# A change to a kernel

A Trainium2 kernel in Tile for eight cores. Each change is traced through the code before it is run; then its result is given, and at the end why.

## The inputs

From the reference program:

~~~python
D_MODEL = 1024
BATCH = 1
SEQ = 256
DEPTH = 1
N_BRANCH = 4
BRANCH_W = D_MODEL // 4
POOL_WINDOWS = (2, 4, 8, 16)
POOL_GROUPS = len(POOL_WINDOWS)
POOL_GW = BRANCH_W // POOL_GROUPS
SG_HEADS = 4
SG_CHUNK = 128
SG_HD = BRANCH_W // SG_HEADS
CONV_WIDTH = 31
ATT_HEADS = 4
ATT_HD = BRANCH_W // ATT_HEADS
ATT_BLOCK = 128
COL_SIZES = (
    BRANCH_W,
    2 * BRANCH_W,
    2 * BRANCH_W,
    BRANCH_W,
    BRANCH_W,
    BRANCH_W,
    ATT_HEADS,
    N_BRANCH * D_MODEL,
)
COL_TOTAL = int(sum(COL_SIZES))
COL_SPLITS = tuple(int(i) for i in np.cumsum(COL_SIZES)[:-1])
N_EXPERTS = 64
TOP_K = 6
N_GROUPS = 8
TOPK_GROUPS = 4
EXPERT_FF = 256
SHARED_FF = 256
ROUTE_SCALE = 2.5
MOE_CHUNK = 128
EPS = 1e-6
N_MOD = 6
kernel_name = "hybrid_pool_sgmlp_conformer_fox_moe_adaln"
_drawn_inputs = setup_float32
def setup_float32(seed: int = 0) -> dict:
    key = jax.random.key(0)
    ks = jax.random.split(key, 32)
    f32 = jnp.float32
    n = lambda i, shape: jax.random.normal(ks[i], shape, dtype=f32)
    L, D, E = DEPTH, D_MODEL, N_EXPERTS
    return {
        "x": n(0, (BATCH, SEQ, D)),
        "c": n(1, (BATCH, D)),
        "w_in": n(2, (L, D, COL_TOTAL)) * D ** -0.5,
        "b_f": 3.0 + 0.5 * n(3, (L, ATT_HEADS)),
        "pool_w": n(4, (L, POOL_GROUPS, POOL_GW, POOL_GW)) * POOL_GW ** -0.5,
        "pool_scale": 1.0 + 0.1 * n(5, (L, BRANCH_W)),
        "sg_ln_g": 1.0 + 0.1 * n(6, (L, BRANCH_W)),
        "sg_ln_b": 0.02 * n(7, (L, BRANCH_W)),
        "sg_w": n(8, (L, SG_HEADS, SG_CHUNK, SG_CHUNK)) * (0.5 * SG_CHUNK ** -0.5),
        "sg_b": 1.0 + 0.1 * n(9, (L, SG_HEADS, SG_CHUNK)),
        "conv_w": n(10, (L, CONV_WIDTH, BRANCH_W)) * CONV_WIDTH ** -0.5,
        "conv_b": 0.02 * n(11, (L, BRANCH_W)),
        "conv_ln_g": 1.0 + 0.1 * n(12, (L, BRANCH_W)),
        "conv_ln_b": 0.02 * n(13, (L, BRANCH_W)),
        "w_branch": n(14, (L, N_BRANCH, BRANCH_W, D)) * BRANCH_W ** -0.5,
        "w_out": n(15, (L, D, D)) * D ** -0.5,
        "mix_norm_g": 1.0 + 0.1 * n(16, (L, D)),
        "ffn_norm_g": 1.0 + 0.1 * n(17, (L, D)),
        "ada_w": n(18, (L, D, N_MOD * D)) * (0.5 * D ** -0.5),
        "ada_b": 0.02 * n(19, (L, N_MOD * D)),
        "router_w": n(20, (L, D, E)) * D ** -0.5,
        "router_bias": 0.01 * n(21, (L, E)),
        "exp_w1": n(22, (L, E, D, EXPERT_FF)) * D ** -0.5,
        "exp_w3": n(23, (L, E, D, EXPERT_FF)) * D ** -0.5,
        "exp_w2": n(24, (L, E, EXPERT_FF, D)) * EXPERT_FF ** -0.5,
        "shared_w1": n(25, (L, D, SHARED_FF)) * D ** -0.5,
        "shared_w3": n(26, (L, D, SHARED_FF)) * D ** -0.5,
        "shared_w2": n(27, (L, SHARED_FF, D)) * SHARED_FF ** -0.5,
        "final_norm_g": 1.0 + 0.1 * n(28, (D,)),
    }
def setup_float32(seed=0):
    import zlib
    import numpy as np
    out = dict(_drawn_inputs(seed))
    spreads = {}
    factors = {'sg_ln_g': 3.095, 'sg_ln_b': 26.535, 'conv_b': 3.527, 'conv_ln_b': 3.761}
    for name, (base, spread) in spreads.items():
        noise = np.random.default_rng([zlib.crc32(name.encode()), seed]).standard_normal(out[name].shape)
        drawn = base * np.exp(spread * noise) if base else spread * noise
        out[name] = __import__('jax').numpy.asarray(drawn.astype(out[name].dtype))
    for name, factor in factors.items():
        out[name] = (out[name] * factor).astype(out[name].dtype)
    return out
def setup_inputs():
    return {k: jnp.asarray(v).astype(jnp.bfloat16) for k, v in setup_float32(0).items()}
~~~

## The kernel

This version passes the check below. Parts that the changes do not touch are left out, as marked.

~~~python
from contextlib import ExitStack
import numpy as np
import ml_dtypes
import concourse.bass as bass
from concourse import mybir
A8 = ("core_a", "core_b", "hbm")
HEAD = ("core_a", "core_b")
BF = mybir.dt.bfloat16
F32 = mybir.dt.float32
ALU = mybir.AluOpType
AF = mybir.ActivationFunctionType
AX = mybir.AxisListType
EPS = 1e-6
CAP = 64
def input_shard_spec():
    return {
        "c": (None, A8),
        "ada_w": (None, A8, None),
        "sg_ln_g": (None, A8),
        "sg_ln_b": (None, A8),
        "sg_w": (None, HEAD, None, None),
        "sg_b": (None, HEAD, None),
# ... lines 23 to 34 left out
def _constants():
# ... lines 36 to 40 left out
    iota = np.broadcast_to(np.arange(64)[None, :], (128, 64))
# ... lines 42 to 46 left out
    for g, w in enumerate((2, 4, 8, 16)):
        P = ((t[:, None] > t[None, :] - w) & (t[:, None] <= t[None, :])).astype(np.float64)
        P = P / np.minimum(t + 1, w)[None, :]
# ... lines 50 to 53 left out
def kernel(tc, ins, outs):
    nc = tc.nc
    out = outs[0]
    G = [list(range(8))]
# ... lines 58 to 62 left out
    V, S, T, P, D = nc.vector, nc.scalar, nc.tensor, nc.gpsimd, nc.sync
    stack = ExitStack()
    with tc.sbuf_pool(name="sb", bufs=1) as sb, \
            tc.tile_pool(name="ps", bufs=4, space=bass.MemoryType.PSUM) as pp:
        early = stack.enter_context(tc.sbuf_pool(name="early", bufs=1))
        cnt = [0, 0]
        def tile(shape, dt=F32, name=None):
            cnt[0] += 1
            return sb.tile(shape, dt, name=name or f"t{cnt[0]}")
        def etile(shape, dt=F32, name=None):
            cnt[0] += 1
            return early.tile(shape, dt, name=name or f"t{cnt[0]}")
        def psum(shape, dt=F32, tag=None):
            if tag is None:
                cnt[1] += 1
                tag = ("ps", "acc")[cnt[1] % 2]
            return pp.tile(shape, dt, tag=tag, name=tag)
        Wall = tile([128, 8, 6144], BF, "w_all")
        W13 = Wall[:, :, 0:4096].rearrange("p e (k m f) -> p e k m f", k=8, m=2)
        W2 = Wall[:, :, 4096:6144].rearrange("p e (k f) -> p e k f", k=2)
        room = [7 * 6144 + 6144]
        def wview(n):
            room[0] -= n
            e, o = divmod(room[0], 6144)
            if o + n > 6144:
                room[0] = (e + 1) * 6144 - n
                raise ValueError((e, o, n))
            return Wall[:, e, o:o + n]
# ... lines 91 to 97 left out
        S.dma_start(out=cact_in[:], in_=ins["c"].rearrange("a p -> p a"))
# ... lines 99 to 102 left out
        D.dma_start(out=x_sb[:, 0, :], in_=xin[:, 0, :])
        D.dma_start(out=x_sb[:, 1, :], in_=xin[:, 1, :])
        D.dma_start(out=ada1[:, 0:1024], in_=ins["ada_w"][0, :, 0:1024])
        D.dma_start(out=ada1[:, 1024:2048], in_=ins["ada_w"][0, :, 1024:2048])
        cst = tile([128, 632], BF, "cst")
        D.dma_start(out=cst[:], in_=cst_d[:, :])
        ident, tri_s, tri_i, negm = (cst[:, 128 * i:128 * i + 128] for i in range(4))
        iota, d4 = cst[:, 512:576], cst[:, 576:608]
        ucode = cst[:, 608:632]
        vrow = etile([72, 128], BF, "vrow")
        S.dma_start(out=vrow[0:48, :], in_=ins["ada_b"][0].rearrange("(m j) -> m j", j=128))
        S.dma_start(out=vrow[48:56, :], in_=ins["mix_norm_g"][0].rearrange("(m j) -> m j", j=128))
        S.dma_start(out=vrow[56:64, :], in_=ins["ffn_norm_g"][0].rearrange("(m j) -> m j", j=128))
        S.dma_start(out=vrow[64:72, :], in_=ins["final_norm_g"].rearrange("(m j) -> m j", j=128))
# ... lines 117 to 122 left out
        D.dma_start(out=wT1[:, :, 0:32], in_=wi[:, :, bass.ds(pid * 32 + 768, 32)])
        D.dma_start(out=wT1[:, :, 32:64], in_=wi[:, :, bass.ds(pid * 32 + 1024, 32)])
        D.dma_start(out=wT1[:, :, 64:96], in_=wi[:, :, bass.ds(pid * 32 + 256, 32)])
        D.dma_start(out=wTM[:, :, 0:32], in_=wi[:, :, bass.ds(pid * 32 + 512, 32)])
        D.dma_start(out=wTM[:, :, 32:64], in_=wi[:, :, bass.ds(pid * 32, 32)])
        D.dma_start(out=wTM[:, :, 64:96], in_=wi[:, :, bass.ds(pid * 32 + 1792, 32)])
        D.dma_start(out=wT2[:, :, 0:64], in_=wi[:, :, bass.ds(hd * 64 + 1280, 64)])
        D.dma_start(out=wT2[:, :, 64:128], in_=wi[:, :, bass.ds(hd * 64 + 1536, 64)])
# ... lines 131 to 142 left out
        P.memset(mhalf[:], -0.5)
        def rsq(dst, src, eps=True):
            if eps:
                P.tensor_scalar(dst, src, EPS, None, ALU.add)
                src = dst
            P.tensor_tensor(dst, src, mhalf[:, 0:dst.shape[1]], ALU.pow)
# ... lines 149 to 161 left out
        wG = Wall[:, 5, 2048:6144].rearrange("p (k n c) -> p k n c", k=8, n=4)
        def load_gate(n):
            for k in range(0, 8, 4):
                D.dma_start(out=wG[:, k:k + 4, n, :], in_=wi[:, k:k + 4, bass.ds(pid * 128 + (2052 + 1024 * n), 128)])
# ... lines 166 to 168 left out
        D.dma_start(out=wb0[:], in_=ins["w_branch"][0, 0].rearrange("(g c) d -> c g d", g=4))
# ... lines 170 to 176 left out
        for n in range(3):
            pat = "(j q) d -> q j d" if n == 1 else "(q j) d -> q j d"
            D.dma_start(out=wb[:, n], in_=ins["w_branch"][0, n + 1].rearrange(pat, j=2))
        wo = etile([128, 8, 128], BF, "wo")
        D.dma_start(out=wo[:], in_=ins["w_out"][0].rearrange("(q j) d -> q j d", j=8))
        rw = tile([128, 8, 64], BF, "rw")
        D.dma_start(out=rw[:], in_=ins["router_w"][0].rearrange("(k p) e -> p k e", p=128))
        rbias = tile([128, 64], BF, "rbias")
        D.dma_start(out=rbias[:], in_=ins["router_bias"][:, :].to_broadcast([128, 64]))
        sw1 = tile([128, 8, 64], BF, "sw13")
        D.dma_start(out=sw1[:, :, 0:32], in_=ins["shared_w1"][0].rearrange("(k p) f -> p k f", p=128))
        D.dma_start(out=sw1[:, :, 32:64], in_=ins["shared_w3"][0].rearrange("(k p) f -> p k f", p=128))
        sw2 = tile([32, 1024], BF, "sw2")
        D.dma_start(out=sw2[:], in_=ins["shared_w2"][0])
        def load_pair(e0):
            for e in (e0, e0 + 1):
                for m, nm in enumerate(("exp_w1", "exp_w3")):
                    v = ins[nm][0, e].rearrange("(k p) f -> p k f", p=128)
                    for k in range(0, 8, 2):
                        D.dma_start(out=W13[:, e, k:k + 2, m, :], in_=v[:, k:k + 2])
            for h in range(2):
                for e in (e0, e0 + 1):
                    v = ins["exp_w2"][0, e].rearrange("(k p) f -> p k f", p=128)
                    for k in range(2):
                        D.dma_start(out=W2[:, e, k, 512 * h:512 * h + 512], in_=v[:, k, 512 * h:512 * h + 512])
        for e0 in (0, 2):
            load_pair(e0)
        e1_in = etile([128, 16], F32, "e1_in")
        e1_all = tile([128, 8, 16], F32, "e1_all")
        e1b_in = etile([128, 32], F32, "e1b_in")
        e1b_all = tile([128, 8, 32], F32, "e1b_all")
        gvs = etile([128, 2, 32], BF, "gvs")
        gv_all = tile([128, 8, 2, 32], BF, "gv_all")
        ysrc = [etile([32, 256], BF, f"ysrc{n}") for n in range(4)]
        ysrc[2] = etile([128, 2, 32], BF, "ysrc2t")
        yall = [tile([128, 2, 256], BF, f"yall{n}") for n in (0, 1)] + [tile([128, 8, 2, 32], BF, "yall2t"),
                                                                      tile([128, 2, 256], BF, "yall3")]
        mgT = tile([128, 256], BF, "mgT")
        mgT_all = tile([128, 8, 256], BF, "mgT_all")
        x2b = tile([128, 2, 128], BF, "x2b")
        x2all = tile([128, 8, 2, 128], BF, "x2all")
        ul = tile([128, 2, 65], F32, "ul")
        ul_all = tile([128, 8, 130], F32, "ul_all")
        frecv = [tile([128, 8, 128], BF, f"frecv{t}") for t in range(2)]
        x3b_t = [tile([128, 130], mybir.dt.uint16, f"x3b{t}") for t in range(2)]
        x3all_t = [tile([128, 8, 130], mybir.dt.uint16, f"x3all{t}") for t in range(2)]
        x3b, x3all = [t[:].bitcast(BF) for t in x3b_t], [t[:].bitcast(BF) for t in x3all_t]
        man = ExitStack()
        shared = [e1_all, e1b_all, gv_all, *yall, mgT_all, x2all, ul_all, *frecv, *x3all_t]
        with tc.collective(replica_groups=G, shared_outs=[t[:] for t in shared], sems=15) as cc:
            def bcast(sem, o, i, **kw):
                inc = cc.remote_dma_broadcast_einops(o, i, remote_sem=cc.sems[sem], **kw)
                cc.wait_inc(cc.sems[sem], inc, acquire=[o])
            E = mybir.EngineType
            man.enter_context(tc.manual_schedule(engines={E.PE, E.Activation, E.DVE, E.Pool}))
            def warm(n, tag="acc"):
                ps = psum([128, 512], F32, tag)
                for i in range(n):
                    T.matmul(ps[:], ones_b[:], wz[:], start=True, stop=True)
# ... lines 236 to 238 left out
            xrs = etile([128, 2], F32, "xrs")
            S.activation(c_act[:], cact_in[:], AF.Silu)
            warm(8)
            S.activation(xn[:, 0, :], x_sb[:, 0, :], AF.Square, scale=1.0 / 32, accum_out=xss[:, 0:1])
            V.scalar_tensor_tensor(xn[:, 1, :], x_sb[:, 1, :], 1.0 / 1024, x_sb[:, 1, :], ALU.mult, ALU.mult,
                                   accum_out=xss[:, 1:2])
# ... lines 245 to 388 left out
            for g in range(4):
                T.transpose(pps[:, g, :], pw[:, g, :], ident[0:64, 0:64])
            def gate_mm(n):
                ps = psum([128, 256], F32, "ps")
                for k in range(8):
                    T.matmul(ps[:], wG[:, k, n, :], hT[k][:], start=(k == 0), stop=(k == 7))
                return ps
            tgt = {}
            def gate_act(n, ps):
                tgt[n] = etile([128, 256], BF, f"tgt{n}")
                S.activation(tgt[n][:], ps[:], AF.Tanh, scale=0.5)
# ... lines 400 to 450 left out
            V.scalar_tensor_tensor(st_sb[:], so[:].rearrange("c (t s) -> c t s", t=2), smf[:, 0:1],
                                   rs_sb[:].unsqueeze(1).to_broadcast([32, 2, 128]), ALU.mult, ALU.add)
            V.tensor_tensor(ysrc[1][:], st_sb[:].rearrange("c t s -> c (t s)"), ug[:], ALU.mult)
            bcast(3, yall[1][:], ysrc[1][:], repeat="R (p j) f -> S (R p) j f", sizes={"j": 2})
# ... lines 455 to 458 left out
            wbf = etile([128, 2, 128], BF, "wbf")
            S.activation(wbf[:], fps[:], AF.Copy)
            gate_act(2, gate_mm(2))
            for t in range(2):
# ... lines 463 to 466 left out
            prod = {}
            def branch(n):
                bp = psum([128, 256], F32, "acc")
                for j in range(2):
                    w = wbf[:, j, :] if n == 0 else wb[:, n - 1, j, :]
                    y = yln if n == 2 else yall[n]
                    T.matmul(bp[:], w, y[:, j, :], start=(j == 0), stop=(j == 1))
                prod[n] = etile([128, 256], F32, f"prod{n}")
                V.scalar_tensor_tensor(prod[n][:], tgt[n][:], 1.0, bp[:], ALU.add, ALU.mult)
            branch(0)
            branch(3)
            ynp = psum([128, 2, 256], BF, "acc")
            yln = etile([128, 2, 256], BF, "yln")
            for j in range(2):
                for t in range(2):
                    T.transpose(ynp[:, j, 128 * t:128 * t + 128], yn[:, t, 128 * j:128 * j + 128], ident)
            for j in range(2):
                S.activation(yln[:, j, :], ynp[:, j, :], AF.Silu, scale=lnf[:, 0, j:j + 1], bias=lnf[:, 1, j:j + 1])
            V.tensor_tensor(prod[0][:], prod[0][:], prod[3][:], ALU.add)
            branch(1)
            V.tensor_tensor(prod[0][:], prod[0][:], prod[1][:], ALU.add)
            branch(2)
            V.tensor_tensor(mgT[:], prod[0][:], prod[2][:], ALU.add)
            bcast(6, mgT_all[:].rearrange("q j f -> q (j f)") if False else mgT_all[:], mgT[:],
                  repeat="R (p j) f -> S (R p) j f", sizes={"j": 8})
            m2 = tile([128, 4, 8], F32, "m2")
            V.tensor_reduce(m2[:].rearrange("p a b -> p (a b)"), e1b_all[:].rearrange("p r f -> p f r"), AX.X, ALU.add)
            V.tensor_tensor(m2[:].rearrange("p a b -> p (a b)"), m2[:].rearrange("p a b -> p (a b)"), vcol[:, 16:48], ALU.add)
            A2 = tile([128, 8], F32, "A2")
            V.scalar_tensor_tensor(A2[:], m2[:, 2, :], 1.0, vcol[:, 56:64], ALU.add, ALU.mult)
            B2 = m2[:, 1, :]
            own = tile([128, 4], F32, "own")
            V.tensor_scalar(own[:, 0:1], m2[:, 0, bass.ds(pid, 1)], 0.5, None, ALU.mult)
            V.tensor_copy(own[:, 1:2], m2[:, 3, bass.ds(pid, 1)])
            V.tensor_copy(own[:, 3:4], vcol[:, bass.ds(pid + 64, 1)])
            warm(4)
            gps = psum([128, 384], F32, "ps")
            for j, i in enumerate((0, 1, 3)):
                T.matmul(gps[:, 128 * j:128 * j + 128], own[:, i:i + 1].to_broadcast([128, 128]), ident_f[:], start=True, stop=True)
            GMF = tile([128, 3, 128], F32, "GMF")
            S.activation(GMF[:].rearrange("p a d -> p (a d)"), gps[:], AF.Copy)
            rwf = tile([128, 8, 64], F32, "rwf")
            S.activation(rwf[:], rw[:], AF.Copy)
            wos = tile([128, 8, 128], BF, "wos")
            P.tensor_tensor(wos[:, 5:8], wo[:, 5:8], GMF[:, 0, :].unsqueeze(1).to_broadcast([128, 3, 128]), ALU.mult)
            V.tensor_tensor(wos[:, 0:5], wo[:, 0:5], GMF[:, 0, :].unsqueeze(1).to_broadcast([128, 5, 128]), ALU.mult)
            V.tensor_copy(own[:, 2:3], A2[:, bass.ds(pid, 1)])
            rwA = tile([128, 64], F32, "rwA")
            V.tensor_scalar(rwA[:], rw[:, bass.ds(pid, 1), :].rearrange("p a e -> p (a e)"), own[:, 2:3], None, ALU.mult)
            onef = tile([128, 1], F32, "onef")
            V.memset(onef[:], 1.0)
            rb5 = tile([128, 64], F32, "rb5")
            V.tensor_scalar(rb5[:], rbias[:], 0.5, None, ALU.add)
            warm(4)
            mtp = psum([128, 256], F32, "acc")
            for k in range(8):
                T.matmul(mtp[:], wos[:, k, :], mgT_all[:, k, :], start=(k == 0), stop=(k == 7))
            mxp = psum([128, 256], F32, "acc")
            def mx_mm(t):
                for k in range(8):
                    T.matmul(mxp[:, 128 * t:128 * t + 128], mgT_all[:, k, 128 * t:128 * t + 128], wos[:, k, :],
                             start=(k == 0), stop=(k == 7))
# ... lines 529 to 531 left out
            xqT = tile([128, 256], F32, "xqT")
            S.activation(xqT[:], x2T[:], AF.Square, scale=1.0 / 32)
            up = psum([128, 2, 65], F32, "ps")
            for t in range(2):
                T.matmul(up[:, t, 0:64], x2T[:, 128 * t:128 * t + 128], rwA[:], start=True, stop=True)
            for t in range(2):
                T.matmul(up[:, t, 64:65], xqT[:, 128 * t:128 * t + 128], onef[:], start=True, stop=True)
            V.tensor_copy(ul[:], up[:])
            bcast(8, ul_all[:], ul[:].rearrange("p t e -> p (t e)"), repeat="R p f -> S p R f")
            mx_mm(1)
            x2s = tile([128, 2, 128], F32, "x2s")
            V.tensor_tensor(x2s[:].rearrange("p a d -> p (a d)"), mxp[:], xo[:].rearrange("p a d -> p (a d)"), ALU.add)
            V.tensor_copy(x2b[:], x2s[:])
            bcast(7, x2all[:], x2b[:], repeat="R p t f -> S p R t f")
            xq = tile([128, 128], F32, "xq")
            c0p = psum([128, 64], F32, "ps")
            for k in range(8):
                T.matmul(c0p[:], B2[:, k:k + 1].to_broadcast([128, 128]), rwf[:, k, :], start=(k == 0), stop=(k == 7))
            c0 = tile([128, 64], F32, "c0")
            V.tensor_copy(c0[:], c0p[:])
            warm(6)
            us = tile([128, 2, 65], F32, "us")
            rs2 = tile([128, 2], F32, "rs2")
            ulv = ul_all[:].rearrange("p r (t e) -> p t e r", t=2)
            ssj = tile([128, 8], F32, "ssj")
            for t in range(2):
                V.tensor_scalar(ssj[:], ulv[:, t, 64, :], EPS / 8, None, ALU.add, ALU.add, accum_out=rs2[:, t:t + 1])
            rsq(rs2[:], rs2[:], False)
            dg = tile([128, 2, 128], BF, "dg")
            for t in range(2):
                P.tensor_scalar(dg[:, t], ident, rs2[:, t:t + 1], None, ALU.mult)
            V.tensor_reduce(us[:, :, 0:64], ulv[:, :, 0:64, :], AX.X, ALU.add)
            sc = tile([128, 2, 64], F32, "sc")
            for t in range(2):
                V.scalar_tensor_tensor(sc[:, t, :], us[:, t, 0:64], rs2[:, t:t + 1], c0[:], ALU.mult, ALU.add)
            S.activation(sc[:], sc[:], AF.Tanh, scale=0.5)
            x2n = tile([128, 2, 8, 128], BF, "x2n")
            P.tensor_scalar(x2n[:, 0], x2all[:, :, 0, :], rs2[:, 0:1], None, ALU.mult)
            warm(8)
            h2T = [tile([128, 256], BF, f"h2T{k}") for k in range(8)]
            def h2_part(ks):
                for k in ks:
                    ps = psum([128, 256], F32, "ps")
                    for t in range(2):
                        T.matmul(ps[:, 128 * t:128 * t + 128], x2all[:, k, t, :], dg[:, t], start=True, stop=True)
                    S.activation(h2T[k][:], ps[:], AF.Identity, bias=B2[:, k:k + 1], scale=A2[:, k:k + 1])
                    warm(1)
            h2_part(range(8))
            sel = tile([128, 2, 64], F32, "sel")
            V.scalar_tensor_tensor(sel[:], sc[:], 0.5, rb5[:].unsqueeze(1).to_broadcast([128, 2, 64]), ALU.mult, ALU.add)
            selg = sel[:].rearrange("p t (g e) -> p (t g) e", e=8)
            h1, l1 = tile([128, 16, 4], F32, "h1"), tile([128, 16, 4], F32, "l1")
            V.tensor_tensor(h1[:], selg[:, :, 0:4], selg[:, :, 4:8], ALU.max)
            V.tensor_tensor(l1[:], selg[:, :, 0:4], selg[:, :, 4:8], ALU.min)
            h2, l2, n2 = tile([128, 16, 2], F32, "h2"), tile([128, 16, 2], F32, "l2"), tile([128, 16, 2], F32, "n2")
            V.tensor_tensor(h2[:], h1[:, :, 0:2], h1[:, :, 2:4], ALU.max)
            V.tensor_tensor(n2[:], h1[:, :, 0:2], h1[:, :, 2:4], ALU.min)
            V.tensor_tensor(l2[:], l1[:, :, 0:2], l1[:, :, 2:4], ALU.max)
            V.tensor_tensor(l2[:], l2[:], n2[:], ALU.max)
            gs, n3, l3 = tile([128, 16], F32, "gs"), tile([128, 16], F32, "n3"), tile([128, 16], F32, "l3")
# ... lines 592 to 603 left out
            V.tensor_tensor(msel[:].rearrange("p t (g e) -> p (t g) e", e=8), selg,
                            gneg[:].unsqueeze(2).to_broadcast([128, 16, 8]), ALU.add)
            etop = tile([128, 2, 8], F32, "etop")
            em = tile([128, 2, 64], F32, "em")
            emb = tile([128, 2, 8], BF, "emb")
            for t in range(2):
                V.max(etop[:, t, :], msel[:, t, :])
            for t in range(2):
                V.tensor_scalar(emb[:, t, :], msel[:, t, bass.ds(pid * 8, 8)], etop[:, t, 5:6], None, ALU.is_ge)
            pps = psum([128, 24], F32, "ps")
            T.matmul(pps[:, 0:8], tri_s, emb[:, 0, :], start=True, stop=True)
            T.matmul(pps[:, 8:16], ones_b[:], emb[:, 0, :], start=True, stop=False)
            T.matmul(pps[:, 8:16], tri_s, emb[:, 1, :], start=False, stop=True)
            T.matmul(pps[:, 16:24], ones_b[:], emb[:, 0, :], start=True, stop=False)
            T.matmul(pps[:, 16:24], ones_b[:], emb[:, 1, :], start=False, stop=True)
            cntf = tile([128, 8], F32, "cntf")
            S.activation(x2n[:, 1], x2all[:, :, 1, :], AF.Copy, scale=rs2[:, 1:2])
            warm(1)
            wsc = tile([128, 2, 64], F32, "wsc")
            wsum = tile([128, 2], F32, "wsum")
            posm = tile([128, 2, 8], BF, "posm")
            V.scalar_tensor_tensor(posm[:], pps[:, 0:16].rearrange("p (t e) -> p t e", t=2), 1.0, emb[:], ALU.add, ALU.mult)
            V.tensor_scalar(posm[:], posm[:], -1.0, None, ALU.add)
            V.tensor_copy(cntf[:], pps[:, 16:24])
            load_pair(4)
            load_pair(6)
            stack.close()
            late = stack.enter_context(tc.sbuf_pool(name="late", bufs=1, reuse_waits="tile"))
            wk = stack.enter_context(tc.sbuf_pool(name="wk", bufs=2, reuse_waits="tile"))
            fsend = [late.tile([128, 8, 128], BF, name=f"fsend{t}") for t in range(2)]
            def build(n):
                S01 = late.tile([128, 2, n, CAP], BF, name=f"S01_{n}", tag=f"S01_{n}")
                for t in range(2):
                    V.tensor_tensor(S01[:, t], iota.unsqueeze(1).to_broadcast([128, n, CAP]),
                                    posm[:, t, :].unsqueeze(2).to_broadcast([128, n, CAP]), ALU.is_equal)
                return S01
            def selt(S01, n):
                SelG = late.tile([128, 2, n, CAP], BF, name=f"SelG_{n}", tag=f"SelG_{n}")
                SelT = late.tile([128, n // 2, 256], BF, name=f"SelT_{n}", tag=f"SelT_{n}")
                for t in range(2):
                    P.tensor_tensor(SelG[:, t], S01[:, t], gto[:, t, :].unsqueeze(2).to_broadcast([128, n, CAP]), ALU.mult)
                ps = psum([128, n // 2, 256], BF, "ps")
                for t in range(2):
                    for q in range(n // 2):
                        T.transpose(ps[:, q, 128 * t:128 * t + 128],
                                    SelG[:, t, 2 * q:2 * q + 2, :].rearrange("p e c -> p (e c)"), ident)
                V.tensor_copy(SelT[:], ps[:])
                return SelT
            def gather(Sel, n):
                X = []
                for k in range(8):
                    ps = psum([128, n * CAP], F32, "ps")
                    for t in range(2):
                        T.matmul(ps[:], x2n[:, t, k, :], Sel[:, t].rearrange("p e c -> p (e c)"), start=(t == 0), stop=(t == 1))
                    xk = late.tile([128, n * CAP], BF, name=f"X{k}_{n}", tag=f"X{k}_{n}")
                    if k % 2 == 0:
                        V.tensor_scalar(xk[:], ps[:], A2[:, k:k + 1], B2[:, k:k + 1], ALU.mult, ALU.add)
                    else:
                        S.activation(xk[:], ps[:], AF.Identity, bias=B2[:, k:k + 1], scale=A2[:, k:k + 1])
                    X.append(xk)
                return X
            def ffn(q, X, parts=((0, 1),), between=None):
                ab = psum([128, 2, 2, 2, CAP], F32, "ps")
                th = wk.tile([128, 2, 128], F32, tag="th", name="th")
                hid = wk.tile([128, 2, 2, CAP], BF, tag="hid", name="hid")
                for part in parts:
                    for ei in part:
                        e = 2 * q + ei
                        for wi_ in range(2):
                            for f in range(2):
                                for k in range(8):
                                    T.matmul(ab[:, wi_, ei, f, :], W13[:, e, k, wi_, 128 * f:128 * f + 128],
                                             X[k][:, CAP * e:CAP * e + CAP], start=(k == 0), stop=(k == 7))
                    a, z = part[0], part[-1] + 1
                    S.activation(th[:, a:z], ab[:, 0, a:z].rearrange("p e f c -> p e (f c)"), AF.Silu)
                    V.tensor_tensor(hid[:, a:z].rearrange("p e f c -> p e (f c)"), th[:, a:z],
                                    ab[:, 1, a:z].rearrange("p e f c -> p e (f c)"), ALU.mult)
                    if between is not None and part is not parts[-1]:
                        between()
                return hid
            def down_h(q, hid, yb, h, split=False):
                o = 512 * h
                if split:
                    yps = [psum([128, 256], F32, "ps") for _ in range(2)]
                    for g in range(2):
                        for f in range(2):
                            for ei in range(2):
                                T.matmul(yps[g][64 * ei:64 * ei + 64, :], hid[:, ei, f, :],
                                         W2[:, 2 * q + ei, f, o + 256 * g:o + 256 * g + 256], start=(f == 0), stop=(f == 1))
                    V.tensor_copy(yb[:, o:o + 256], yps[0][:])
                    S.activation(yb[:, o + 256:o + 512], yps[1][:], AF.Copy)
                    return
                yp = psum([128, 512], F32, "ps")
                for f in range(2):
                    for ei in range(2):
                        T.matmul(yp[64 * ei:64 * ei + 64, :], hid[:, ei, f, :],
                                 W2[:, 2 * q + ei, f, o:o + 512], start=(f == 0), stop=(f == 1))
                if h == 0:
                    V.tensor_copy(yb[:, 0:512], yp[:])
                else:
                    S.activation(yb[:, 512:1024], yp[:], AF.Copy)
            def down(q, hid):
                yb = wk.tile([128, 1024], BF, tag="yb", name="yb")
                for h in range(2):
                    down_h(q, hid, yb, h)
                return yb
            def combine(yb, ST, acc, last=False, order=((0, 0), (1, 0), (0, 1), (1, 1))):
                for t, h in order:
                    T.matmul(acc[t][h][:], ST[:, 128 * t:128 * t + 128], yb[:, 512 * h:512 * h + 512],
                             start=False, stop=last)
            S01 = build(8)
            sa = psum([128, 256], F32, "ps")
            for k in range(8):
                T.matmul(sa[0:64, :], sw1[:, k, :], h2T[k][:], start=(k == 0), stop=(k == 7))
            shh = tile([32, 256], F32, "shh")
            shb = tile([32, 256], BF, "shb")
            S.activation(shh[:], sa[0:32, :], AF.Silu)
            sh3 = tile([32, 256], F32, "sh3")
            S.activation(sh3[:], sa[32:64, :], AF.Copy)
            P.tensor_tensor(shb[:], shh[:], sh3[:], ALU.mult)
            X = gather(S01, 8)
            for t in range(2):
                V.tensor_scalar(em[:, t, :], msel[:, t, :], etop[:, t, 5:6], None, ALU.is_ge)
            for t in range(2):
                V.scalar_tensor_tensor(wsc[:, t, :], sc[:, t, :], 1.0, em[:, t, :], ALU.add, ALU.mult,
                                       accum_out=wsum[:, t:t + 1])
            V.reciprocal(wsum[:], wsum[:])
            gto = tile([128, 2, 8], F32, "gto")
            for t in range(2):
                V.tensor_scalar(gto[:, t, :], wsc[:, t, bass.ds(pid * 8, 8)], wsum[:, t:t + 1], 2.5, ALU.mult, ALU.mult)
            hid0 = ffn(0, X)
            acc = [[psum([128, 512], F32, "acc") for _ in range(2)] for _ in range(2)]
            for t in range(2):
                for h in range(2):
                    T.matmul(acc[t][h][:], shb[:, 128 * t:128 * t + 128], sw2[:, 512 * h:512 * h + 512], start=True, stop=False)
            SelT = selt(S01, 8)
            hid1 = ffn(1, X)
            y0 = down(0, hid0)
            hid2 = ffn(2, X)
            combine(y0, SelT[:, 0], acc)
            y1 = down(1, hid1)
            uc = tile([128, 24], F32, "uc")
            for rnd in range(3):
                V.scalar_tensor_tensor(uc[:, 8 * rnd:8 * rnd + 8], cntf[:], float(CAP * (rnd + 1)),
                                       ucode[:, 8 * rnd:8 * rnd + 8], ALU.is_gt, ALU.mult)
            us_ = tile([128, 24], F32, "us_")
            uc2 = tile([128, 24], F32, "uc2")
# ... lines 751 to 768 left out
            y2 = []
            def mid():
                combine(y1, SelT[:, 1], acc)
                y2.append(down(2, hid2))
            hid3 = ffn(3, X, parts=((0,), (1,)), between=mid)
            combine(y2[0], SelT[:, 2], acc)
            y3 = wk.tile([128, 1024], BF, tag="yb", name="yb")
            down_h(3, hid3, y3, 0, split=True)
            down_h(3, hid3, y3, 1, split=True)
            def unit(i):
                e = nc.values_load(cmi[0:1, bass.ds(i, 1)], engines=(E.PE, E.DVE), min_val=0, max_val=7)
                pc = late.tile([128, 2], F32, name="pc", tag="pc")
                V.tensor_scalar(pc[:].unsqueeze(2), posm[:, :, bass.ds(e, 1)], r64[:, bass.ds(i, 1)], None, ALU.subtract)
                Su, Gu = (late.tile([128, 2, CAP], BF, name=n, tag=n) for n in ("Su", "Gu"))
                for t in range(2):
                    V.tensor_scalar(Su[:, t], iota, pc[:, t:t + 1], None, ALU.is_equal)
                for t in range(2):
                    V.tensor_scalar(Gu[:, t], Su[:, t], gto[:, t, bass.ds(e, 1)], None, ALU.mult)
                Xu = late.tile([128, 8, CAP], BF, name="Xu", tag="Xu")
                for g in range(2):
                    ps = psum([128, 4, CAP], F32, "ps")
                    for kk in range(4):
                        for t in range(2):
                            T.matmul(ps[:, kk, :], x2n[:, t, 4 * g + kk, :], Su[:, t], start=(t == 0), stop=(t == 1))
                    for kk in range(4):
                        k = 4 * g + kk
                        if g == 0:
                            V.tensor_scalar(Xu[:, k, :], ps[:, kk, :], A2[:, k:k + 1], B2[:, k:k + 1], ALU.mult, ALU.add)
                        else:
                            S.activation(Xu[:, k, :], ps[:, kk, :], AF.Identity, bias=B2[:, k:k + 1], scale=A2[:, k:k + 1])
                pst = psum([64, 256], BF, "ps")
                for t in range(2):
                    T.transpose(pst[:, 128 * t:128 * t + 128], Gu[:, t, :], ident)
                STu = late.tile([64, 256], BF, name="STu", tag="STu")
                V.tensor_copy(STu[:], pst[:])
                ab = psum([64, 2, 256], F32, "ps")
                for k in range(8):
                    T.matmul(ab[:].rearrange("p m f -> p (m f)"), Xu[:, k, :],
                             W13[:, bass.ds(e, 1), k].rearrange("p a m f -> p (a m f)"), start=(k == 0), stop=(k == 7))
                thu = late.tile([64, 256], F32, name="thu", tag="thu")
                hb = late.tile([64, 256], BF, name="hb", tag="hb")
                S.activation(thu[:], ab[:, 0, :], AF.Silu)
                V.tensor_tensor(hb[:], thu[:], ab[:, 1, :], ALU.mult)
                hps = psum([128, 2, CAP], BF, "ps")
                for f in range(2):
                    T.transpose(hps[:, f, :], hb[:, 128 * f:128 * f + 128], ident[0:64, 0:64])
                hu = late.tile([128, 2, CAP], BF, name="hu", tag="hu")
                V.tensor_copy(hu[:], hps[:])
                yu = late.tile([64, 1024], BF, name="yu", tag="yu")
                for h in range(2):
                    yp = psum([64, 512], F32, "ps")
                    for f in range(2):
                        T.matmul(yp[:], hu[:, f, :], W2[:, bass.ds(e, 1), f, 512 * h:512 * h + 512].rearrange("p a f -> p (a f)"),
                                 start=(f == 0), stop=(f == 1))
                    if h == 0:
                        V.tensor_copy(yu[:, 0:512], yp[:])
                    else:
                        S.activation(yu[:, 512:1024], yp[:], AF.Copy)
                combine(yu, STu, acc)
            man.close()
            nu = nc.values_load(cmi[0:1, 24:25], min_val=0, max_val=24)
# ... lines 830 to 832 left out
                    with tc.For_i(1, nu, 1) as i:
                        unit(i)
            man.enter_context(tc.manual_schedule(engines={E.PE, E.Activation, E.DVE, E.Pool}))
            combine(y3, SelT[:, 3], acc, last=True, order=((0, 0), (0, 1), (1, 0), (1, 1)))
            def fview(t, h):
                return fsend[t][:, 4 * h:4 * h + 4, :]
            def evac(t, h, eng):
                a = acc[t][h][:].rearrange("p (r d) -> p r d", r=4)
                if eng is V:
                    V.tensor_copy(fview(t, h), a)
                else:
                    S.activation(fview(t, h), a, AF.Copy)
            warm(8, "ps")
            for t in range(2):
                evac(t, 0, V)
                evac(t, 1, S)
            for t in range(2):
                bcast(9 + t, frecv[t][:], fsend[t][:], rearrange="R p S f -> S p R f")
            x3 = tile([128, 2, 128], F32, "x3")
            rs3 = tile([128, 2], F32, "rs3")
            fos = []
            for t in range(2):
                fo = psum([128, 128], F32, "ps")
                for r in range(8):
                    T.matmul(fo[:], ident, frecv[t][:, r, :], start=(r == 0), stop=(r == 7))
                fos.append(fo)
            for t in range(2):
                V.tensor_tensor(x3[:, t, :], fos[t][:], GMF[:, 1, :], ALU.mult)
                V.tensor_tensor(x3[:, t, :], x3[:, t, :], x2s[:, t, :], ALU.add)
                S.activation(xq[:], x3[:, t, :], AF.Square, scale=1.0 / 32, accum_out=x3b[t][:, 128:130].bitcast(F32))
                P.tensor_tensor(x3b[t][:, 0:128], x3[:, t, :], GMF[:, 2, :], ALU.mult)
                bcast(11 + t, x3all_t[t][:], x3b_t[t][:], repeat="R p f -> S p R f")
            o = [late.tile([128, 8, 128], BF, name=f"o{t}") for t in range(2)]
            def ss3(t):
                V.tensor_scalar(ssj[:], x3all[t][:, :, 128:130].bitcast(F32).rearrange("p r f -> p (r f)"), EPS / 8, None,
                                ALU.add, ALU.add, accum_out=rs3[:, t:t + 1])
                rsq(rs3[:, t:t + 1], rs3[:, t:t + 1], False)
            def store(t):
                for h in range(2):
                    ov, iv = o[t][:, 4 * h:4 * h + 4], x3all[t][:, 4 * h:4 * h + 4, 0:128]
                    V.tensor_scalar(ov, iv, rs3[:, t:t + 1], None, ALU.mult)
                    (D, S)[h].dma_start(out=out[0, 128 * t:128 * t + 128, 512 * h:512 * h + 512],
                                        in_=ov.rearrange("p r d -> p (r d)"))
# ... lines 876 to 882 left out
~~~

## The check

Each version is built for the chip and then run in the instruction-level simulator with its race detector on. The run must end, and the outputs must be finite and agree with the reference within bounds. A version can fail by a data race, a semaphore race, a deadlock, NaN or inf, wrong values, a read of memory that it has not written, or a refusal by the build. The simulator fills memory that was never written with NaN and refuses most reads of bytes that still belong to an earlier tile. Tile gives a tile its slot at its first write; tiles of one tag take their slots in the order in which the code first writes them, while other ready work may be reordered; a deadlock over slots is found when the kernel is built.

## Change 1, to the kernel above

~~~diff
--- before.py
+++ after.py
@@ -188,17 +188,35 @@
         D.dma_start(out=sw1[:, :, 32:64], in_=ins["shared_w3"][0].rearrange("(k p) f -> p k f", p=128))
         sw2 = tile([32, 1024], BF, "sw2")
         D.dma_start(out=sw2[:], in_=ins["shared_w2"][0])
+        def load_w13(e, m, n):
+            v = ins[("exp_w1", "exp_w3")[m]][0, e].rearrange("(k p) f -> p k f", p=128)
+            for k in range(0, 8, 8 // n):
+                D.dma_start(out=W13[:, e, k:k + 8 // n, m, :], in_=v[:, k:k + 8 // n])
+        def load_w2(e, h0, h1):
+            v = ins["exp_w2"][0, e].rearrange("(k p) f -> p k f", p=128)
+            D.dma_start(out=W2[:, e, :, h0:h1], in_=v[:, :, h0:h1])
         def load_pair(e0):
+            if e0 == 0:
+                for e in (0, 1):
+                    for m in range(2):
+                        load_w13(e, m, 4)
+                for h in range(2):
+                    for e in (0, 1):
+                        v = ins["exp_w2"][0, e].rearrange("(k p) f -> p k f", p=128)
+                        for k in range(2):
+                            D.dma_start(out=W2[:, e, k, 512 * h:512 * h + 512], in_=v[:, k, 512 * h:512 * h + 512])
+                return
             for e in (e0, e0 + 1):
-                for m, nm in enumerate(("exp_w1", "exp_w3")):
-                    v = ins[nm][0, e].rearrange("(k p) f -> p k f", p=128)
-                    for k in range(0, 8, 2):
-                        D.dma_start(out=W13[:, e, k:k + 2, m, :], in_=v[:, k:k + 2])
-            for h in range(2):
+                for m in range(2):
+                    load_w13(e, m, 2 if (e, m) == (7, 1) else 1)
+            if e0 < 6:
                 for e in (e0, e0 + 1):
-                    v = ins["exp_w2"][0, e].rearrange("(k p) f -> p k f", p=128)
-                    for k in range(2):
-                        D.dma_start(out=W2[:, e, k, 512 * h:512 * h + 512], in_=v[:, k, 512 * h:512 * h + 512])
+                    load_w2(e, 0, 1024)
+            else:
+                load_w2(6, 0, 512)
+                load_w2(7, 0, 512)
+                load_w2(6, 512, 1024)
+                load_w2(7, 512, 1024)
         for e0 in (0, 2):
             load_pair(e0)
         e1_in = etile([128, 16], F32, "e1_in")
@@ -513,6 +531,10 @@
             V.tensor_copy(own[:, 2:3], A2[:, bass.ds(pid, 1)])
             rwA = tile([128, 64], F32, "rwA")
             V.tensor_scalar(rwA[:], rw[:, bass.ds(pid, 1), :].rearrange("p a e -> p (a e)"), own[:, 2:3], None, ALU.mult)
+            sw1A = tile([128, 8, 64], BF, "sw13A")
+            P.tensor_tensor(sw1A[:], sw1[:], A2[:].unsqueeze(2).to_broadcast([128, 8, 64]), ALU.mult)
+            B2b = tile([128, 8], BF, "B2b")
+            V.tensor_copy(B2b[:], B2)
             onef = tile([128, 1], F32, "onef")
             V.memset(onef[:], 1.0)
             rb5 = tile([128, 64], F32, "rb5")
@@ -547,6 +569,9 @@
             c0p = psum([128, 64], F32, "ps")
             for k in range(8):
                 T.matmul(c0p[:], B2[:, k:k + 1].to_broadcast([128, 128]), rwf[:, k, :], start=(k == 0), stop=(k == 7))
+            sbp = psum([64, 1], F32, "ps")
+            for k in range(8):
+                T.matmul(sbp[:], sw1[:, k, :], B2b[:, k:k + 1], start=(k == 0), stop=(k == 7))
             c0 = tile([128, 64], F32, "c0")
             V.tensor_copy(c0[:], c0p[:])
             warm(6)
@@ -558,6 +583,8 @@
                 V.tensor_scalar(ssj[:], ulv[:, t, 64, :], EPS / 8, None, ALU.add, ALU.add, accum_out=rs2[:, t:t + 1])
             rsq(rs2[:], rs2[:], False)
             dg = tile([128, 2, 128], BF, "dg")
+            sbias = tile([64, 1], F32, "sbias")
+            V.tensor_copy(sbias[:], sbp[:])
             for t in range(2):
                 P.tensor_scalar(dg[:, t], ident, rs2[:, t:t + 1], None, ALU.mult)
             V.tensor_reduce(us[:, :, 0:64], ulv[:, :, 0:64, :], AX.X, ALU.add)
@@ -568,15 +595,25 @@
             x2n = tile([128, 2, 8, 128], BF, "x2n")
             P.tensor_scalar(x2n[:, 0], x2all[:, :, 0, :], rs2[:, 0:1], None, ALU.mult)
             warm(8)
-            h2T = [tile([128, 256], BF, f"h2T{k}") for k in range(8)]
-            def h2_part(ks):
-                for k in ks:
-                    ps = psum([128, 256], F32, "ps")
+            h2T = [tile([128, 2, 256], BF, f"h2T{k}") for k in range(4)]
+            for q in range(4):
+                ps = psum([128, 2, 256], F32, "ps")
+                for kk in range(2):
                     for t in range(2):
-                        T.matmul(ps[:, 128 * t:128 * t + 128], x2all[:, k, t, :], dg[:, t], start=True, stop=True)
-                    S.activation(h2T[k][:], ps[:], AF.Identity, bias=B2[:, k:k + 1], scale=A2[:, k:k + 1])
-                    warm(1)
-            h2_part(range(8))
+                        T.matmul(ps[:, kk, 128 * t:128 * t + 128], x2all[:, 2 * q + kk, t, :], dg[:, t], start=True, stop=True)
+                S.activation(h2T[q][:], ps[:], AF.Copy)
+                warm(1)
+            S.activation(x2n[:, 1], x2all[:, :, 1, :], AF.Copy, scale=rs2[:, 1:2])
+            sa = psum([128, 256], F32, "ps")
+            for k in range(8):
+                T.matmul(sa[0:64, :], sw1A[:, k, :], h2T[k // 2][:, k % 2, :], start=(k == 0), stop=(k == 7))
+            shh = tile([32, 256], F32, "shh")
+            shb = tile([32, 256], BF, "shb")
+            sh3 = tile([32, 256], F32, "sh3")
+            S.activation(shh[:], sa[0:32, :], AF.Silu, bias=sbias[0:32, :])
+            S.activation(sh3[:], sa[32:64, :], AF.Identity, bias=sbias[32:64, :])
+            P.tensor_tensor(shb[:], shh[:], sh3[:], ALU.mult)
+            warm(2)
             sel = tile([128, 2, 64], F32, "sel")
             V.scalar_tensor_tensor(sel[:], sc[:], 0.5, rb5[:].unsqueeze(1).to_broadcast([128, 2, 64]), ALU.mult, ALU.add)
             selg = sel[:].rearrange("p t (g e) -> p (t g) e", e=8)
@@ -617,8 +654,6 @@
             T.matmul(pps[:, 16:24], ones_b[:], emb[:, 0, :], start=True, stop=False)
             T.matmul(pps[:, 16:24], ones_b[:], emb[:, 1, :], start=False, stop=True)
             cntf = tile([128, 8], F32, "cntf")
-            S.activation(x2n[:, 1], x2all[:, :, 1, :], AF.Copy, scale=rs2[:, 1:2])
-            warm(1)
             wsc = tile([128, 2, 64], F32, "wsc")
             wsum = tile([128, 2], F32, "wsum")
             posm = tile([128, 2, 8], BF, "posm")
@@ -633,9 +668,9 @@
             fsend = [late.tile([128, 8, 128], BF, name=f"fsend{t}") for t in range(2)]
             def build(n):
                 S01 = late.tile([128, 2, n, CAP], BF, name=f"S01_{n}", tag=f"S01_{n}")
-                for t in range(2):
-                    V.tensor_tensor(S01[:, t], iota.unsqueeze(1).to_broadcast([128, n, CAP]),
-                                    posm[:, t, :].unsqueeze(2).to_broadcast([128, n, CAP]), ALU.is_equal)
+                for eng, t, a, z in ((P, 1, 6, 8), (V, 0, 0, 8), (V, 1, 0, 6)):
+                    eng.tensor_tensor(S01[:, t, a:z], iota.unsqueeze(1).to_broadcast([128, z - a, CAP]),
+                                      posm[:, t, a:z].unsqueeze(2).to_broadcast([128, z - a, CAP]), ALU.is_equal)
                 return S01
             def selt(S01, n):
                 SelG = late.tile([128, 2, n, CAP], BF, name=f"SelG_{n}", tag=f"SelG_{n}")
@@ -712,15 +747,10 @@
                     T.matmul(acc[t][h][:], ST[:, 128 * t:128 * t + 128], yb[:, 512 * h:512 * h + 512],
                              start=False, stop=last)
             S01 = build(8)
-            sa = psum([128, 256], F32, "ps")
-            for k in range(8):
-                T.matmul(sa[0:64, :], sw1[:, k, :], h2T[k][:], start=(k == 0), stop=(k == 7))
-            shh = tile([32, 256], F32, "shh")
-            shb = tile([32, 256], BF, "shb")
-            S.activation(shh[:], sa[0:32, :], AF.Silu)
-            sh3 = tile([32, 256], F32, "sh3")
-            S.activation(sh3[:], sa[32:64, :], AF.Copy)
-            P.tensor_tensor(shb[:], shh[:], sh3[:], ALU.mult)
+            acc = [[psum([128, 512], F32, "acc") for _ in range(2)] for _ in range(2)]
+            for t in range(2):
+                for h in range(2):
+                    T.matmul(acc[t][h][:], shb[:, 128 * t:128 * t + 128], sw2[:, 512 * h:512 * h + 512], start=True, stop=False)
             X = gather(S01, 8)
             for t in range(2):
                 V.tensor_scalar(em[:, t, :], msel[:, t, :], etop[:, t, 5:6], None, ALU.is_ge)
@@ -732,10 +762,6 @@
             for t in range(2):
                 V.tensor_scalar(gto[:, t, :], wsc[:, t, bass.ds(pid * 8, 8)], wsum[:, t:t + 1], 2.5, ALU.mult, ALU.mult)
             hid0 = ffn(0, X)
-            acc = [[psum([128, 512], F32, "acc") for _ in range(2)] for _ in range(2)]
-            for t in range(2):
-                for h in range(2):
-                    T.matmul(acc[t][h][:], shb[:, 128 * t:128 * t + 128], sw2[:, 512 * h:512 * h + 512], start=True, stop=False)
             SelT = selt(S01, 8)
             hid1 = ffn(1, X)
             y0 = down(0, hid0)
@@ -842,7 +868,7 @@
                     V.tensor_copy(fview(t, h), a)
                 else:
                     S.activation(fview(t, h), a, AF.Copy)
-            warm(8, "ps")
+            warm(7, "ps")
             for t in range(2):
                 evac(t, 0, V)
                 evac(t, 1, S)
@@ -860,7 +886,7 @@
                 V.tensor_tensor(x3[:, t, :], fos[t][:], GMF[:, 1, :], ALU.mult)
                 V.tensor_tensor(x3[:, t, :], x3[:, t, :], x2s[:, t, :], ALU.add)
                 S.activation(xq[:], x3[:, t, :], AF.Square, scale=1.0 / 32, accum_out=x3b[t][:, 128:130].bitcast(F32))
-                P.tensor_tensor(x3b[t][:, 0:128], x3[:, t, :], GMF[:, 2, :], ALU.mult)
+                (V, P)[t].tensor_tensor(x3b[t][:, 0:128], x3[:, t, :], GMF[:, 2, :], ALU.mult)
                 bcast(11 + t, x3all_t[t][:], x3b_t[t][:], repeat="R p f -> S p R f")
             o = [late.tile([128, 8, 128], BF, name=f"o{t}") for t in range(2)]
             def ss3(t):
~~~

### Trace

1. Hunks in the diff's order.
 - Loads: `load_pair` is rewritten with `load_w13` and `load_w2`. It touches `W13` and `W2` (views of `Wall`) and the sync DMA queue.
 - `sw1A` [128,8,64] BF is written on Pool, and `B2b` [128,8] BF on Vector.
 - `sbp` [64,1] F32 is a new PSUM tile of tag "ps", with eight matmuls.
 - `sbias` [64,1] F32 is copied from `sbp` on Vector.
 - `h2T` becomes four tiles [128,2,256] without the affine. `x2n[:, 1]` and the shared-expert `sa`, `shh`, `sh3`, `shb` move up.
 - The old `x2n[:, 1]` and its `warm(1)` are removed.
 - `build` splits S01 between Pool and Vector.
 - `acc` and its seed matmuls move before `gather`.
 - `warm(8, "ps")` becomes 7, and the x3b product for t=0 moves to Vector.

2. Does the load cover all bytes? For e0=0, `load_w13(e, m, 4)` steps k by 2 (0, 2, 4, 6), as before, and W2 is as before. For e0=2, n=1 gives one trip: `W13[:, e, 0:8, m, :]` from `v[:, 0:8]`, both [128,8,256]. `load_w2(2, 0, 1024)` moves [128,2,1024] on both sides. For e0=6, (7,1) uses n=2, with k=0 and 4. W2 of experts 6 and 7 goes in halves 0:512 and 512:1024. Every expert gets both halves. A 128-partition DMA spreads over 16 engines: 8 partitions times 8 runs each is 64 short runs, far below 65,535.

3. Can the larger loads block what the small ones did not? Expert 5's `W13` overlaps `wG`, which is `Wall[:, 5, 2048:6144]`, so its load waits for the gate matmuls. Those precede `load_pair(4)` on PE in the code and need nothing from it. The union of waits over a pair is unchanged, and the queue order over the pairs is unchanged, so no new cycle appears. The lines that make other `wview` tiles are partly left out.

4. Is the algebra preserved? Before, h2T[k] was A2[:,k]*(x2*rs2)+B2[:,k], contracted with `sw1[:, k, :]`. Now `h2T[q]` holds x2*rs2 for k=2q and 2q+1. `sa` sums `sw1A[:, k, :]` (sw1 times A2[:,k] per partition) against `h2T[k // 2][:, k % 2, :]`. At k=0 this reads h2T[0][:,0], at k=5 h2T[2][:,1], at k=7 h2T[3][:,1]. The remaining term is the sum over k of sw1[:,k,:]^T B2[:,k]. That is `sbp`: lhsT [128,64], rhs `B2b[:, k:k+1]` [128,1], output [64,1]. Row f matches row f of `sa`, so `sbias` as a per-partition bias is the right term. The extra bf16 rounding of weights and bias has the size of the rounding formerly applied to h2T.

5. Are bias partitions aligned? `shh` uses input `sa[0:32]` with `sbias[0:32]`; `sh3` uses `sa[32:64]` with `sbias[32:64]`. Both operands of the latter start at partition 32, with 32 rows. The output starts at 0, the same shift as in the former `Copy`. Bias is an fp32 SBUF pointer, the kind of operand the Trainium skill's ScalarE page allows for ACTIVATE.

6. PSUM of the new h2 loop: [128,2,256] F32 is 2048 bytes, exactly one bank. Four matmuls per tile each use `start=True` on disjoint 128-column ranges. The skill's PSUM page says `first_mm` clears bits of the whole bank but not data; nothing accumulates later, so all 512 columns stay right. The one reader is the ACT copy of the whole tile.

7. Slots of "ps" (four): `up`, `c0p`, `sbp`, h2 q=0, q=1, q=2, q=3, `sa`, `pps`. The q=3 tile reuses the slot of `sbp`, freed by `V.tensor_copy(sbias[:], sbp[:])`. On Vector this copy stands after the `ssj` operations, which wait for the `ul_all` broadcast, and before anything that needs h2. `sa` takes q=0's slot, freed by ACT. `pps` takes q=1's slot, also freed by ACT. Does any of these wait on a later PE instruction? No: each releaser needs only earlier matmuls. `dg` on Pool needs `rsq`, which needs `rs2` from Vector before the copy.

8. Who writes the new operands? `A2` and `m2` are written by Vector above `sw1A` and `B2b`. `sw1` comes by DMA. `sw1A` is read by PE through the tile, with Pool as writer. `sw1A` and `A2` are SBUF, legal for Pool; a bf16 tensor times broadcast fp32 also occurs in the `wos` line. `rs2` is final before the earlier `x2n[:, 1]`, since it already feeds `P.tensor_scalar(x2n[:, 0] ...)` and `x2all` is fully received for the h2 matmuls.

9. Does `acc` taken earlier starve tag "acc"? Its four tiles occupy all four slots until evacuation. Between the new and the old place stand `gather` ("ps"), Vector work and `ffn(0, X)` ("ps"). No `warm` with the default tag stands there. The former occupants are warm tiles without readers, or tiles read long before. Each seed has `start=True` over a full bank, and later `combine` uses `start=False`. `shb` is written on Pool before the seed, and the tile dependency holds PE.

10. S01: Pool writes t=1, experts 6:8; Vector writes t=0, 0:8 and t=1, 0:6. The union is everything and the pieces are disjoint. `posm` and `iota` are SBUF. The skill does not say which comparisons Pool supports, but its `tensor_tensor` is an ordinary two-input loop. S01 lies over closed "early" memory: does Vector wait too when Pool writes first? Vector's inputs come from `pps`, so PE's earlier reads are complete; `posm` also follows the sc/h2 chain of ACT and Pool reads of `wo` (through `wos` into `mtp`). Remote sends from early tiles precede data consumed by this point. No unordered early reader shows in the printed lines.

11. Pool queue cycle check: `shb` waits for ACT's `shh` and `sh3`; these wait for `sa`, which waits for `sw1A` and `h2T`, all earlier on Pool and ACT. Pool's S01 part then waits for `posm`. Lines 592 to 603 are left out, and nothing ACT needs for `sa` comes after them.

12. `x3b[0]`: Vector multiplies two fp32 SBUF tensors, both starting at partition 0, into bytes 0:256. ACT's `accum_out` goes to elements 128:130. The broadcast reads both after tracked writes. `warm(7, "ps")` only shortens a filler.

13. Space in `sb`: `sw1A` adds 1024 bytes, `B2b` and `sbias` a few dozen. `h2T` stays 4096 bytes (4 times 1024). The total cannot be formed from the printed lines, and the growth is small.

14. No fault is found. The riskiest new accesses are the Pool write of `S01[:, 1, 6:8]` over recycled memory, closed by the `posm` dependency, and `sbias[32:64, :]`, closed by matching partitions with `sa[32:64, :]`. The residual risk is a build rule on Pool's `is_equal` or space. A pass is forecast.

Verdict before the run: it passes the check (chance of passing: 86 in 100).

### Result

The version was refused by the build.

~~~text
AssertionError: tensor_tensor on nc.gpsimd: is_equal with in0 dt.bfloat16, in1 dt.bfloat16 and out dt.bfloat16 has no Pool-engine datapath: with a floating-point out the Pool engine runs only pow, or add, subtract and mult on floating-point inputs (neuron-cc: NCC_IBIR766 "the Pool engine only supports pow/add/subtract/mult for float TensorTensor", or NCC_IXCG966 / NCC_IXCG083 when in0 is a 32- or 64-bit integer); use nc.vector.tensor_tensor
~~~

## Trying a fix

The message refuses a `tensor_tensor` on `nc.gpsimd` with `is_equal`, in0, in1 and out all bfloat16; with a floating-point out, Pool has only pow, add, subtract and mult. In `build`, change 1 put `(P, 1, 6, 8)` first in the loop's tuple, so `eng` is Pool there and compares `iota` with `posm[:, 1, 6:8]` into `S01`. Step 14 named this only as a risk. A repair can give those two experts' columns to an engine that has the comparison. The two Vector pieces already run this operation on these dtypes, so widening t=1 to 0:8 gives the same values without an extra instruction. The other printed Pool `tensor_tensor` calls use `mult` or `pow`, so none needs mending.

~~~diff
--- before.py
+++ after.py
@@ -669,5 +669,5 @@
             def build(n):
                 S01 = late.tile([128, 2, n, CAP], BF, name=f"S01_{n}", tag=f"S01_{n}")
-                for eng, t, a, z in ((P, 1, 6, 8), (V, 0, 0, 8), (V, 1, 0, 6)):
+                for eng, t, a, z in ((V, 0, 0, 8), (V, 1, 0, 8)):
                     eng.tensor_tensor(S01[:, t, a:z], iota.unsqueeze(1).to_broadcast([128, z - a, CAP]),
                                       posm[:, t, a:z].unsqueeze(2).to_broadcast([128, z - a, CAP]), ALU.is_equal)
~~~

Both comparisons now run on Vector over [128, 8, 64], as before change 1, and `S01` is still written whole. No wait or tile is added. The build stopped in `build`, so what follows it is untested: the early `acc` seeds and Vector's `x3b` product. The space of `sw1A` and the race detector's view of `sbias[32:64, :]` and the larger loads are untested too. None shows a fault in the printed lines, so a pass is likely. Chance of passing: 87 in 100.

The patched version passed the check.

The pass confirms the cause: with every comparison on Vector, the build accepts `build`, and no second fault shows. It gives up Pool's share of `S01`; the rest of the change stays. It adds no wait. The patch cures the fault for the check; it was not run on a chip, and the other hunks passed together, none proven alone.

## Why change 1 failed

The rule is the build's: on Pool a `tensor_tensor` with a floating-point output takes only pow, or add, subtract and mult on floating-point inputs. Before the change `build` issued both comparisons through `V.tensor_tensor`, so the rule did not touch them.

On a chip. The build refuses this version, so no program exists and nothing reaches a chip.

The trace in hindsight. Step 10 visited the right line and let it pass. It raised the doubt over Pool's comparisons, set it aside by taking Pool's `tensor_tensor` for "an ordinary two-input loop", and went on to memory and coverage; only step 14 called it a risk. The Trainium skill's GPSIMD page describes that loop for an add, which does not show that each ALU operation runs there. The step checked that the bytes were covered and that `posm` and `iota` were in SBUF, but never the triple of engine, operation and dtype.

The printed code gave a hint: its Pool `tensor_tensor` calls use `ALU.mult` and `ALU.pow`, while `ALU.is_equal` stood only on Vector. Step 14 did name "a build rule on Pool's `is_equal`", yet ranked it as a residual risk beneath a forecast pass. The pass of the patched version shows that the other risk it named, space, did not come true.

To carry over. When a change moves an elementwise `tensor_tensor` from Vector to Pool, check the ALU operation together with the dtypes: with a floating-point output Pool takes only pow, or add, subtract and mult on floating-point inputs, so a comparison such as `is_equal` with such an output cannot move there.
